# A change to a kernel

A Trainium2 kernel in raw Bass. Each change is traced through the code before it is run; then its result is given, and at the end why.

## The inputs

From the reference program:

~~~python
D_MODEL = 1024
BATCH = 1
SEQ = 256
DEPTH = 1
N_META = 16
S5_GROUP = 16
S5_GROUPS = 32
S5_WIDTH = S5_GROUP * S5_GROUPS
S5_STATE = 64
DT_MIN = 0.001
DT_MAX = 0.1
HG_HEADS = 4
HG_HEAD_DIM = 128
HG_WIDTH = HG_HEADS * HG_HEAD_DIM
CHUNK = 64
N_BRANCH = 2
IN_WIDTH = S5_WIDTH + 4 * HG_WIDTH + N_BRANCH * D_MODEL
IN_SPLITS = (S5_WIDTH, S5_WIDTH + HG_WIDTH, S5_WIDTH + 2 * HG_WIDTH,
             S5_WIDTH + 3 * HG_WIDTH, S5_WIDTH + 4 * HG_WIDTH)
N_EXPERTS = 32
TOP_K = 4
D_EXPERT = D_MODEL
SWIGLU_ALPHA = 1.702
SWIGLU_LIMIT = 7.0
MOE_BLOCK = 256
EPS = 1e-6
kernel_name = "hybrid_s5_hgrn2_moe_meta"
~~~

The reference program's inputs, by name, type and shape:

~~~text
x: float32 [1, 256, 1024]
meta_tokens: float32 [16, 1024]
norm1_gain: float32 [1, 1024]
w_in: float32 [1, 1024, 4608]
s5_lambda_re: float32 [1, 32, 64]
s5_lambda_im: float32 [1, 32, 64]
s5_log_dt: float32 [1, 32]
s5_b_re: float32 [1, 32, 64, 16]
s5_b_im: float32 [1, 32, 64, 16]
s5_c_re: float32 [1, 32, 16, 64]
s5_c_im: float32 [1, 32, 16, 64]
s5_d: float32 [1, 32, 16]
s5_w_glu: float32 [1, 512, 512]
hgrn_lb_logits: float32 [2, 512]
hgrn_norm_gain: float32 [1, 512]
w_branch_s5: float32 [1, 512, 1024]
w_branch_hgrn: float32 [1, 512, 1024]
w_out: float32 [1, 1024, 1024]
norm2_gain: float32 [1, 1024]
w_router: float32 [1, 1024, 32]
b_router: float32 [1, 32]
w_gate_up: float32 [1, 32, 1024, 2048]
b_gate_up: float32 [1, 32, 2048]
w_down: float32 [1, 32, 1024, 1024]
b_down: float32 [1, 32, 1024]
final_norm_gain: float32 [1024]
~~~

## The kernel

This version passes the check below. Parts that the changes do not touch are left out, as marked.

~~~python
from contextlib import ExitStack
import numpy as np
import concourse.bass as bass
from concourse import mybir
F32 = mybir.dt.float32
I32 = mybir.dt.int32
U32 = mybir.dt.uint32
ALU = mybir.AluOpType
ACT = mybir.ActivationFunctionType
AX = mybir.AxisListType.X
P = 128
META, SEQ = 16, 256
TOK = META + SEQ
D = 1024
KD = D // P
W5 = 512
KW = W5 // P
HEADS = 4
STATES = 32 * 64
ST = STATES // P
TT = SEQ // P
E = 32
TOPK = 4
LATE = 5
SLOTS = 64
EXTRA = 16
ITEMS = E + EXTRA
PIECES = 12
DOWN = PIECES - KD
PC = 2048
EPS = 1e-6
LIMIT = 7.0
LEVELS = [64, 32, 16, 8, 4, 2, 1]
MAGIC = 1.5 * 2.0 ** 23
TWO_PI = 6.2831850
GELU_C = 2 * 0.7978845608028654
C_ID, C_TRI, C_MASK = 0, P, 2 * P
C_T = C_MASK + len(LEVELS) * 64
C_IE = C_T + TOK
C_IS = C_IE + E
C_GC = C_IS + SLOTS
C_GB = C_GC + 2
C_PI = C_GB + 2
C_ALL = C_PI + 1
def shape_constants():
# ... lines 46 to 60 left out
    c[:, C_PI] = p
    return c
def build(nc, a, out):
    with ExitStack() as ctx:
        def sb(name, shape, dt=F32):
            return ctx.enter_context(nc.sbuf_tensor(name, shape, dt))
        def sem(name):
            return ctx.enter_context(nc.semaphore(name))
# ... lines 69 to 71 left out
        gates = sb("gates", [P, 2 * KD, SEQ])
        w_mix = sb("w_mix", [P, 10240])
        ones = sb("ones", [P, P])
        prow = sb("prow", [32, P])
        pcol = sb("pcol", [P, 32])
# ... lines 77 to 83 left out
        def at(t, lo, *dims):
            n = int(np.prod(dims))
            v = t[:, lo:lo + n]
            if len(dims) == 1:
                return v
            names = "abcd"[:len(dims)]
            return v.rearrange("p (%s) -> p %s" % (" ".join(names), " ".join(names)),
                               **{k: d for k, d in zip(names, dims)})
        ringf = ring[:, :, :].rearrange("p a b -> p (a b)")
# ... lines 93 to 113 left out
        NT = TOK
# ... lines 115 to 138 left out
        g5 = at(ringf, M0 + 2048, KW, SEQ)
        fT = at(ringf, M0 + 3072, KW, TOK)
        sg = at(ringf, M0 + 4160, KW, SEQ)
        bc = at(ringf, M0 + 5184, 1024)
        kc = at(ringf, M0 + 6208, 1024)
        dec = at(ringf, M0 + 7232, 1024)
        qk = at(ringf, M0 + 8256, 1024)
        stot = at(ringf, M0 + 9280, 8, P)
        tmpl = at(ringf, M0 + 10304, 8, 64)
        qe = at(ringf, M0 + 3072, 1024)
        kh = at(ringf, M0 + 10816, KW, 144)
        eb = at(ringf, M0 + 1024, 1024)
        khT = at(ringf, M0 + 4160, KW, P)
        khTm = ringf[0:META, M0 + 4672:M0 + 4672 + W5]
        st0 = at(ringf, M0 + 5184, KW, P)
        st1 = at(ringf, M0 + 5696, KW, P)
        o2 = at(ringf, M0 + 7232, 1024)
        yh = at(ringf, M0 + 8256, KW, SEQ)
        orn = at(ringf, M0 + 6208, 1024)
        w_out = at(ringf, 0, KD, D)
        mrg = xnT
        w_glu = at(w_mix, 0, KW, W5)
        w_b5 = at(w_mix, 2048, KW, D)
        w_bh = at(w_mix, 6144, KW, D)
        x2 = at(w_mix, 0, TT, D)
        x2T = at(w_mix, 2048, KD, SEQ)
        xgT = at(w_mix, 4096, KD, SLOTS)
        hT = at(w_mix, 4608, 4, 2, SLOTS)
        gt = at(w_mix, 5120, 512)
        sgm = at(w_mix, 5632, 512)
        up = at(w_mix, 6144, 512)
        ysl = at(w_mix, 6656, 512)
        ctr = at(w_mix, 7168, SEQ)
        pick = at(w_mix, 7424, TT, SLOTS)
        pickw = at(w_mix, 7552, TT, 2, SLOTS)
        ohb = at(w_mix, 7808, SLOTS)
        wrt = at(w_mix, 9472, KD, E)
        brt = w_mix[0:1, 9728:9728 + E]
        gatesf = gates[:, :, :].rearrange("p a b -> p (a b)")
        bgu = gatesf[:, 0:2 * D]
        bdn = gatesf[:, 2 * D:3 * D]
        fgain = gatesf[:, 3 * D:4 * D]
        ps = [ctx.enter_context(nc.psum_tensor(f"ps{i}", [P, 512], F32)) for i in range(8)]
        lg, ex, mask, slot, wt = ([rout[:, 64 * j + 32 * t:64 * j + 32 * t + E] for t in range(TT)] for j in range(5))
        mx = [rout[:, 320 + 8 * t:328 + 8 * t] for t in range(TT)]
        nmx = [rout[:, 336 + t:337 + t] for t in range(TT)]
        den = [rout[:, 338 + t:339 + t] for t in range(TT)]
        ixf = [rout[:, 340 + 4 * t:344 + 4 * t] for t in range(TT)]
        cnt, cx, first = (rout[0:E, 348 + j:349 + j] for j in range(3))
        neg = rout[0:E, 352:352 + P]
        oh = rout[0:E, 480:480 + ITEMS + 2]
        ohc = rout[0:E, 530:530 + ITEMS]
        j3 = rout[0:E, 578:626]
        half = rout[0:1, 626:628]
        slT = rout[0:E, 640:640 + SEQ]
        wtT = rout[0:E, 896:896 + SEQ]
        islot = at(rout, 1152, TT, ITEMS + 2)
        iwt = at(rout, 1256, TT, ITEMS + 2)
        s = {}
        for n in """consts xload0 xload1 meta rows s5rows bload cload glu_w branch5_w branchh_w out_w expert_rows
                    router_w router_b lastgain win0 win1 out_stored
                    ones_set xs_ready xs_free turned_x xnT_ready turned_m xmT_ready
                    rows_turned cols_ready s5rows_turned s5cols_ready s5r_exp s5r_ang s5r_sin s5r_v
                    bz_ready b_turned b_laid c_turned c_laid
                    proj proj_free bu bu_free ph rounded sines scanned xs5 y_add ysum ydone
                    gelu_in gelu_sig g5_ready glu_mm glu_sig f_sig q_sig og_sig f_ready logf
                    kq_ready decay_in decay_out level_in level_mm level_used diag_mm
                    eb_in eb_out kh_in kh_exp kh_ready kh_turned khT_ready st_mm st0_ready st1_ready stot_ready
                    qe_ready o_mm o2_ready ms_mm yh_ready y5_ready gate_sig br_mm br_free mrg_ready wo_mm
                    h_ready x2_ready x2_turned x2T_ready logit_mm logits_in exped mask_ready
                    rank_mm slot_ready tr_mm cnt_ready start_mm oh_ready item_mm items_ready idx_ready
                    rms_out ohb_used diag_ready inv_mm
                    pick_ready gathered xg_ready gate_in gate_sg h_done yT_ready
                    ct_mm ct_ready ysl_ready comb0 comb1 added0 added1 piece_used w_last
                    acol dch ach w_gate w_up pad_zero ohb_ready h_turned hT_ready  w_pickw var_in root_out""".split():
            s[n] = sem(n)
        landed = [sem(f"landed{i}") for i in range(PIECES)]
        x_d = a["x"].rearrange("b (t p) d -> p (b t) d", p=P)
        win_d = a["w_in"].rearrange("l (k p) n -> p (l k) n", p=P)
        gu_d = a["w_gate_up"].rearrange("l e (k p) n -> p (l e k) n", p=P)
        dn_d = a["w_down"].rearrange("l e (k p) n -> p (l e k) n", p=P)
        GROUPS = [0, 2, 1, 3, 4, 5, 6, 7, 8]
        NG = len(GROUPS)
        def up_piece(q, e, i):
            q.dma_start(ring[:, i:i + 1, :], gu_d[:, bass.ds(e * KD + i, 1), :]).then_inc(landed[i], 16)
        def down_piece(q, e, j, odd):
            q.dma_start(ring[:, bass.ds(odd * DOWN + (KD + j), 1), :].rearrange("p a (c n) -> p (a c) n", c=2),
                        dn_d[:, bass.ds(e * KD + 2 * j, 2), :]).then_inc(landed[KD + j], 16)
        block = ctx.enter_context(nc.Block())
        @block.sync
        def _(sp):
            for t in range(TT):
                sp.dma_start(x[:, t, :], x_d[:, t, :]).then_inc(s["xload%d" % t], 16)
            sp.dma_start(xm[:, :], a["meta_tokens"]).then_inc(s["meta"], 16)
            pr = lambda n, k: a[n].rearrange("l (k p) -> (l k) p", p=P)
            sp.dma_start(prow[0:8, :], pr("norm1_gain", 8)).then_inc(s["rows"], 16)
            sp.dma_start(prow[8:16, :], pr("norm2_gain", 8)).then_inc(s["rows"], 16)
            sp.dma_start(prow[16:24, :], pr("hgrn_lb_logits", 8)).then_inc(s["rows"], 16)
            sp.dma_start(prow[24:28, :], pr("hgrn_norm_gain", 4)).then_inc(s["rows"], 16)
            sp.dma_start(prow[28:32, :], a["s5_d"].rearrange("l (k g) h -> (l k) (g h)", k=4)).then_inc(s["rows"], 16)
            used = 0
            for n in range(NG):
                if n >= 2:
                    used += 3 if GROUPS[n - 2] == 3 else 4
                    sp.wait_ge(s["proj"], used)
                g = GROUPS[n]
                sp.dma_start(win[n % 2], win_d[:, :, g * 512:(g + 1) * 512]).then_inc(s["win%d" % (n % 2)], 16)
                if n == 2:
                    sp.dma_start(w_glu, a["s5_w_glu"].rearrange("l (k p) n -> p (l k) n", p=P)).then_inc(s["glu_w"], 16)
                if n == 4:
# ... lines 249 to 251 left out
            sp.wait_ge(s["proj"], 4 * NG - 1)
            sp.dma_start(w_out, a["w_out"].rearrange("l (k p) n -> p (l k) n", p=P)).then_inc(s["out_w"], 16)
            sp.wait_ge(s["br_mm"], 16)
            sp.dma_start(wrt, a["w_router"].rearrange("l (k p) n -> p (l k) n", p=P)).then_inc(s["router_w"], 16)
            sp.dma_start(brt, a["b_router"]).then_inc(s["router_b"], 16)
            for i in range(4, KD):
                up_piece(sp, 0, i)
            for j in range(DOWN):
                down_piece(sp, 0, j, 0)
            sp.wait_ge(s["mrg_ready"], 4)
            sp.dma_start(bgu[0:E, :], a["b_gate_up"].rearrange("l e n -> (l e) n")).then_inc(s["expert_rows"], 16)
            sp.dma_start(bdn[0:E, :], a["b_down"].rearrange("l e n -> (l e) n")).then_inc(s["expert_rows"], 16)
            sp.dma_start(fgain, a["final_norm_gain"].rearrange("(o n) -> o n", o=1).to_broadcast([P, D])).then_inc(s["lastgain"], 16)
            sp.wait_ge(s["wo_mm"], 4)
            for i in range(4):
                up_piece(sp, 0, i)
# ... lines 268 to 272 left out
            def expert_of(w):
                return sp.value_load(idx[0:1, bass.ds(w, 1)], min_val=0, max_val=E - 1)
            def load_up(v, e, landings):
                for i in range(KD):
                    if i < KD - 1:
                        sp.wait_ge(s["piece_used"], v * PIECES + i + (2 if i == KD - 2 else 1))
                    else:
                        sp.wait_ge(landed[KD], landings * 16)
                    up_piece(sp, e, i)
            def load_down(v, e):
                for j in range(DOWN):
                    if j == 0:
                        sp.wait_ge(s["piece_used"], (v + 1) * PIECES)
                    else:
                        sp.wait_ge(landed[KD + j], (v + 2) * 16)
                    down_piece(sp, e, j, v % 2)
# ... lines 289 to 301 left out
        def _(pool):
            nc.gpsimd.memset(ones[:, :], 1.0).then_inc(s["ones_set"], 1)
            pool.wait_ge(s["mrg_ready"], 4)
            for q in range(1, 4):
                nc.gpsimd.memset(ohb[32 * q:32 * q + 32, :], 0.0)
                nc.gpsimd.memset(bgu[32 * q:32 * q + 32, :], 0.0)
                last = nc.gpsimd.memset(bdn[32 * q:32 * q + 32, :], 0.0)
            last.then_inc(s["pad_zero"], 1)
        @block.scalar
        def _(act):
            n_ach = [0]
            def link(ins):
                n_ach[0] += 1
                ins.then_inc(s["ach"], 1)
                act.wait_ge(s["ach"], n_ach[0])
            def f(o, i, fn, **k):
                return nc.scalar.activation(o, i, fn, **k)
            act.dma_start(cst[:, :], a["shape_consts"]).then_inc(s["consts"], 16)
            act.dma_start(s5r[:, 0, :], a["s5_lambda_re"].rearrange("l (i g) p -> (l i) (g p)", g=2)).then_inc(s["s5rows"], 16)
# ... lines 321 to 326 left out
            def root(n, v):
                act.wait_ge(s["var_in"], n)
                f(v, v, ACT.Sqrt).then_inc(s["root_out"], 1)
# ... lines 330 to 339 left out
            def turns_of(i):
                if i >= 1:
                    act.wait_ge(s["rounded"], i)
                f(turns, steps, ACT.Identity, scale=s5c[:, 1, i:i + 1]).then_inc(s["ph"], 1)
            def sines_of(i):
                act.wait_ge(s["rounded"], i + 1)
                if i >= 2:
                    act.wait_ge(s["xs5"], i - 1)
                f(sinT[i % 2], frac[i % 2], ACT.Sin, scale=-TWO_PI)
                if i >= 1:
                    act.wait_ge(s["sines"], i)
                link(f(absf, frac[i % 2], ACT.Abs))
                f(cosT[i % 2], absf, ACT.Sin, scale=-TWO_PI, bias=zero_c[:, 1:2]).then_inc(s["sines"], 1)
            n_proj = [0]
            def proj_copy(dst, rows=P):
                n = n_proj[0]
                n_proj[0] += 1
                act.wait_ge(s["proj"], n + 1)
                f(dst, ps[n % 2][0:rows, 0:dst.free_size()], ACT.Copy).then_inc(s["proj_free"], 1)
# ... lines 359 to 369 left out
            def next_proj():
                d = dsts.pop(0)
                proj_copy(*d) if isinstance(d, tuple) else proj_copy(d)
# ... lines 373 to 406 left out
                next_proj()
            act.wait_ge(s["proj_free"], 4 * NG - 1)
            def gate_sigmoids(b):
                f(gates[:, 4 * b:4 * b + 4, :], gates[:, 4 * b:4 * b + 4, :], ACT.Sigmoid).then_inc(s["gate_sig"], 1)
            gate_sigmoids(0)
            gate_sigmoids(1)
            act.wait_ge(s["o_mm"], 1)
            for b in range(2):
                f(o2[:, 512 * b:512 * b + 512], ps[4 + b][:, :], ACT.Square).then_inc(s["o2_ready"], 1)
            act.wait_ge(s["ms_mm"], 1)
            f(rms[:, 0:8], ps[7][:, 0:8], ACT.Sqrt, scale=1.0 / P, bias=zero_c[:, 2:3]).then_inc(s["rms_out"], 1)
            gate_sigmoids(2)
            gate_sigmoids(3)
            root(4, small[:, 32:33])
            root(5, small[:, 33:34])
            act.wait_ge(s["logits_in"], TT)
            for t in range(TT):
                f(ex[t], lg[t], ACT.Exp, bias=nmx[t]).then_inc(s["exped"], 1)
            act.wait_ge(s["idx_ready"], 1)
            n_items = act.value_load(idx[0:1, ITEMS:ITEMS + 1], min_val=E, max_val=ITEMS)
            def combine_parts(w):
                act.wait_ge(s["ct_mm"], w + 1)
                f(ctr, ps[5][:, 0:SEQ], ACT.Copy).then_inc(s["ct_ready"], 1)
            with act.Fori(0, n_items) as w:
                combine_parts(w)
                act.wait_ge(s["gate_in"], w + 1)
                f(sgm, gt, ACT.Sigmoid, scale=1.702).then_inc(s["gate_sg"], 1)
                act.wait_ge(s["piece_used"], (w + 1) * PIECES)
                f(ysl, ps[2][:, :], ACT.Copy).then_inc(s["ysl_ready"], 1)
            combine_parts(n_items)
            root(6, small[:, 40:41])
            root(7, small[:, 41:42])
        @block.tensor
        def _(pe):
            def mm(o, l, r, start, stop):
                return nc.tensor.matmul(o, l, r, start=start, stop=stop, skip_group_check=True)
            def tr(o, i, n=P):
                return nc.tensor.transpose(o, i, ident[0:n, 0:n])
            pe.wait_ge(s["consts"], 16)
            pe.wait_ge(s["ones_set"], 1)
            pe.wait_ge(s["rows"], 80)
            tr(ps[6][:, 0:32], prow[:, :], 32).then_inc(s["rows_turned"], 1)
            for t in range(TT):
                pe.wait_ge(s["xs_ready"], t + 1)
                for k in range(KD):
                    last = tr(ps[2 * t + k // 4][:, (k % 4) * P:(k % 4 + 1) * P], (xs, xs2)[t][:, k * P:(k + 1) * P])
                last.then_inc(s["turned_x"], 1)
            pe.wait_ge(s["xs_ready"], 3)
            for k in range(KD):
                last = tr(ps[5][:, k * META:(k + 1) * META], xmn[:, k * P:(k + 1) * P], META)
            last.then_inc(s["turned_m"], 1)
            n_proj = [0]
            def proj_tile(n, m):
                g = GROUPS[n]
                if m == 0:
                    pe.wait_ge(s["win%d" % (n % 2)], 16 * (n // 2 + 1))
                q = n_proj[0]
                n_proj[0] += 1
                if q >= 2:
                    pe.wait_ge(s["proj_free"], q - 1)
                for k in range(KD):
                    if g == 3:
                        lo, hi = ((META, META + P), (META + P, TOK), (0, META))[m]
                        last = mm(ps[q % 2][0:hi - lo, :], xnT[:, k, lo:hi], win[n % 2][:, k, :], k == 0, k == KD - 1)
                    else:
                        lo = 0 if g in (0, 2) else META
                        last = mm(ps[q % 2][:, 0:TOK - lo], win[n % 2][:, k, m * P:(m + 1) * P], xnT[:, k, lo:TOK],
                                  k == 0, k == KD - 1)
                last.then_inc(s["proj"], 1)
            def bu(i):
                if i >= 2:
                    pe.wait_ge(s["bu_free"], i - 1)
                r = 32 * (i % 4)
                for c in range(2):
                    last = mm(ps[2 + 2 * (i % 2) + c][:, 0:TOK], blk[r:r + 32, c, i // 4, :], uT[r:r + 32, i // 4, :], True, True)
                last.then_inc(s["bu"], 1)
            def y_of(i):
                pe.wait_ge(s["xs5"], i + 1)
                r, t = 32 * (i % 4), i // 4
                o = ps[6 + t // 2][r:r + 32, (t % 2) * SEQ:(t % 2 + 1) * SEQ]
                mm(o, blk[:, 2, t, r:r + 32], xre[i % 2][:, META:TOK], True, False)
                mm(o, blk[:, 3, t, r:r + 32], xim[i % 2][:, META:TOK], False, True).then_inc(s["ysum"], 1)
            pe.wait_ge(s["xnT_ready"], 1)
            for m in range(3):
                proj_tile(0, m)
            pe.wait_ge(s["s5r_v"], 2)
            for j, row in enumerate((4, 5, 2, 3)):
                last = tr(ps[7][:, j * ST:(j + 1) * ST], s5r[:, row, :], ST)
            last.then_inc(s["s5rows_turned"], 1)
            proj_tile(0, 3)
            pe.wait_ge(s["bz_ready"], 1)
            for c in range(2):
                for t in range(4):
                    last = tr(ps[2 + c][:, t * P:(t + 1) * P], bz[:, c, t, :])
            last.then_inc(s["b_turned"], 1)
            for c in range(2):
                for t in range(4):
                    last = tr(ps[4 + c][:, t * P:(t + 1) * P], cz[:, c, t, :])
            last.then_inc(s["c_turned"], 1)
            tiles = [(n, m) for n in range(1, NG) for m in range(3 if GROUPS[n] == 3 else 4)]
            pe.wait_ge(s["b_laid"], 1)
            pe.wait_ge(s["proj_free"], 4)
            bu(0)
            pe.wait_ge(s["c_laid"], 1)
            bu(1)
            for i in range(ST):
                proj_tile(*tiles.pop(0))
                if i + 2 < ST:
                    bu(i + 2)
                y_of(i)
            for _ in range(2):
                proj_tile(*tiles.pop(0))
            pe.wait_ge(s["glu_w"], 16)
            pe.wait_ge(s["g5_ready"], 1)
            for m in range(KW):
                for k in range(KW):
                    last = mm(ps[6 + m // 2][:, (m % 2) * SEQ:(m % 2 + 1) * SEQ], w_glu[:, k, m * P:(m + 1) * P], g5[:, k, :],
                              k == 0 and m % 2 == 0, k == KW - 1)
            last.then_inc(s["glu_mm"], 1)
            for _ in range(3):
                proj_tile(*tiles.pop(0))
            pe.wait_ge(s["kh_ready"], 1)
            pe.wait_ge(s["glu_sig"], 1)
            for h in range(HEADS):
                tr(ps[6][0:META, h * P:(h + 1) * P], kh[:, h, 0:META])
                last = tr(ps[7][:, h * P:(h + 1) * P], kh[:, h, META:META + P])
            last.then_inc(s["kh_turned"], 1)
            pe.wait_ge(s["kq_ready"], 2)
# ... lines 535 to 557 left out
            pe.wait_ge(s["qe_ready"], 1)
            pe.wait_ge(s["st1_ready"], 1)
            pe.wait_ge(s["stot_ready"], 1)
            for h in range(HEADS):
                for c in range(TT):
                    j = 2 * h + c
                    o = ps[4 + j // 4][:, (j % 4) * P:(j % 4 + 1) * P]
                    mm(o, (st0, st1)[c][:, h, :], qe[:, j * P:(j + 1) * P], j % 4 == 0, False)
                    last = mm(o, v_a[:, c, h * P:(h + 1) * P], stot[:, j, :], False, j % 4 == 3)
            last.then_inc(s["o_mm"], 1)
            def branch(br, b):
                w, y = ((w_b5, y5), (w_bh, yh))[br]
                for j in range(2):
                    m = 2 * b + j
                    for k in range(KW):
                        last = mm(ps[4 * br + b][:, j * SEQ:(j + 1) * SEQ], w[:, k, m * P:(m + 1) * P], y[:, k, :],
                                  k == 0 and j == 0, k == KW - 1)
                    last.then_inc(s["br_mm"], 1)
            pe.wait_ge(s["branch5_w"], 16)
            pe.wait_ge(s["y5_ready"], 1)
            pe.wait_ge(s["proj_free"], 4 * NG - 1)
            pe.wait_ge(s["level_used"], 7)
            branch(0, 0)
            pe.wait_ge(s["o2_ready"], 2)
            for j in range(8):
                last = mm(ps[7][:, j:j + 1], o2[:, j * P:(j + 1) * P], ones[:, 0:1], j == 0, j == 7)
            last.then_inc(s["ms_mm"], 1)
            branch(0, 1)
            pe.wait_ge(s["diag_ready"], 1)
            for b in range(2):
                last = mm(ps[6 + b][:, :], ones[:, :], qe[:, 512 * b:512 * b + 512], True, True)
            last.then_inc(s["inv_mm"], 1)
            branch(0, 2)
            branch(0, 3)
            pe.wait_ge(s["branchh_w"], 16)
            pe.wait_ge(s["yh_ready"], 2)
            for b in range(4):
                branch(1, b)
            pe.wait_ge(s["out_w"], 16)
            for t in range(TT):
                for b in range(2):
                    for k in range(KD):
                        if t == 0 and b == 0 and k % 2 == 0:
                            pe.wait_ge(s["mrg_ready"], k // 2 + 1)
                        last = mm(ps[2 * t + b][:, :], mrg[:, k, t * P:(t + 1) * P], w_out[:, k, 512 * b:512 * b + 512],
                                  k == 0, k == KD - 1)
                    last.then_inc(s["wo_mm"], 1)
            for t in range(TT):
                pe.wait_ge(s["x2_ready"], t + 1)
                for k in range(KD):
                    last = tr(ps[4 + 2 * t + k // 4][:, (k % 4) * P:(k % 4 + 1) * P], x2[:, t, k * P:(k + 1) * P])
                last.then_inc(s["x2_turned"], 1)
            pe.wait_ge(s["router_w"], 16)
            pe.wait_ge(s["router_b"], 16)
            pe.wait_ge(s["x2T_ready"], TT)
            for k in range(KD):
                for t in range(TT):
                    mm(ps[t][:, 0:E], x2T[:, k, t * P:(t + 1) * P], wrt[:, k, :], k == 0, False)
            for t in range(TT):
                mm(ps[t][:, 0:E], ones[0:1, :], brt, False, True).then_inc(s["logit_mm"], 1)
            pe.wait_ge(s["mask_ready"], 1)
            mm(ps[0][:, 0:E], tri, mask[0], True, True)
            mm(ps[1][:, 0:E], tri, mask[1], True, False)
            mm(ps[1][:, 0:E], ones[:, :], mask[0], False, True)
            for t in range(TT):
                last = mm(ps[2][0:E, 0:1], mask[t], ones[:, 0:1], t == 0, t == TT - 1)
            last.then_inc(s["rank_mm"], 1)
            pe.wait_ge(s["slot_ready"], 1)
            for t in range(TT):
                tr(ps[3][0:E, t * P:(t + 1) * P], slot[t])
                last = tr(ps[3][0:E, (2 + t) * P:(3 + t) * P], wt[t])
            last.then_inc(s["tr_mm"], 1)
            pe.wait_ge(s["cnt_ready"], 1)
            mm(ps[2][0:E, 1:2], tri[0:E, 0:E], cx, True, True)
            mm(ps[2][0:1, 2:3], ones[0:E, 0:1], cx, True, True).then_inc(s["start_mm"], 1)
            pe.wait_ge(s["oh_ready"], 1)
            for t in range(TT):
                o = ps[4 + t]
                mm(o[:, 0:ITEMS], slT[:, t * P:(t + 1) * P], oh[:, 0:ITEMS], True, False)
                mm(o[:, 0:ITEMS], neg, ohc, False, True)
                mm(o[:, 64:64 + ITEMS], wtT[:, t * P:(t + 1) * P], oh[:, 0:ITEMS], True, True)
            mm(ps[6][0:1, 0:ITEMS], cst[0:E, C_PI:C_PI + 1], oh[:, 0:ITEMS], True, True).then_inc(s["item_mm"], 1)
            pe.wait_ge(s["expert_rows"], 32)
            def gather(w):
                pe.wait_ge(s["pick_ready"], w + 1)
                for k in range(KD):
                    for t in range(TT):
                        last = mm(ps[3][:, k * SLOTS:(k + 1) * SLOTS], x2[:, t, k * P:(k + 1) * P], pick[:, t, :],
                                  k == 0 and t == 0, t == TT - 1)
                last.then_inc(s["gathered"], 1)
            def turn_last(w1):
                pe.wait_ge(s["w_pickw"], w1)
                pe.wait_ge(s["added1"], w1)
                for t in range(TT):
                    last = tr(ps[5][:, t * P:(t + 1) * P], pickw[:, t, :, :].rearrange("p a b -> p (a b)"))
                last.then_inc(s["ct_mm"], 1)
            def add_last(w):
                pe.wait_ge(s["ct_ready"], w + 1)
                pe.wait_ge(s["ysl_ready"], w + 1)
                pe.wait_ge(s["added0"], w + 1)
                for t, sm in ((0, "comb0"), (1, "comb1")):
                    for b in range(2):
                        hs = slice(SLOTS * b, SLOTS * (b + 1))
                        last = mm(ps[(6, 4)[t] + b][:, :], ctr[hs, t * P:(t + 1) * P], ysl[hs, :], True, True)
                    last.then_inc(s[sm], 1)
            pe.wait_ge(s["idx_ready"], 1)
            turn_last(1)
            gather(0)
            n_items = pe.value_load(idx[0:1, ITEMS:ITEMS + 1], min_val=E, max_val=ITEMS)
            n_pairs = pe.value_load(idx[0:1, ITEMS + 2:ITEMS + 3], min_val=E // 2, max_val=ITEMS // 2)
            def item(w, odd):
                pe.wait_ge(s["h_done"], w + 1)
                pe.wait_ge(s["ohb_ready"], w + 1)
                for k in range(-1, KD):
                    if k == 0:
                        pe.wait_ge(s["xg_ready"], w + 1)
                    if k >= 0:
                        pe.wait_ge(landed[k], 16 * (w + 1))
                    lhs, wk = (ohb, bgu) if k < 0 else (xgT[:, k, :], ring[:, k, :])
                    wv = wk.rearrange("p (h f g) -> p g h f", h=2, g=2)
                    for g in range(2):
                        for h in range(2):
# ... lines 680 to 684 left out
                for c in range(4):
                    last = tr(ps[3][:, c * P:(c + 1) * P], up[:, c * P:(c + 1) * P])
                last.then_inc(s["h_turned"], 1)
                for h in range(2):
                    last = mm(ps[2][SLOTS * h:SLOTS * (h + 1), :], ohb, bdn[:, 512 * h:512 * h + 512], True, False)
                last.then_inc(s["ohb_used"], 1)
                pe.wait_ge(s["hT_ready"], w + 1)
                for k in range(KD):
# ... lines 693 to 695 left out
                    for h in range(2):
                        last = mm(ps[2][SLOTS * h:SLOTS * (h + 1), :], hT[:, k % 4, k // 4, :],
                                  wv[:, 512 * h:512 * h + 512],
                                  False, k == KD - 1)
                    if k % 2 == 1:
                        last.then_inc(s["piece_used"], 1)
# ... lines 702 to 708 left out
        def _(dve):
            n_dch = [0]
            V = nc.vector
            def link(ins):
                n_dch[0] += 1
                ins.then_inc(s["dch"], 1)
                dve.wait_ge(s["dch"], n_dch[0])
            def tt(o, i0, i1, op):
                return V.tensor_tensor(out=o, in0=i0, in1=i1, op=op)
            def ts(o, i, s1, s2, op0, op1=None):
                return V.tensor_scalar(o, i, s1, s2, op0, op1) if op1 is not None else V.tensor_scalar(o, i, s1, None, op0)
            def stt(o, i0, sc, i1, op0, op1):
                return V.scalar_tensor_tensor(out=o, in0=i0, scalar=sc, in1=i1, op0=op0, op1=op1)
            def wide(col, n):
                return col.unsqueeze(2).to_broadcast([col.shape[0], col.shape[1], n])
            MU, AD, SU = ALU.mult, ALU.add, ALU.subtract
            V.memset(zero_c[:, 0:1], 0.0)
# ... lines 726 to 752 left out
            R = lambda j: s5r[:, j, :]
# ... lines 754 to 808 left out
            def fraction(i):
                dve.wait_ge(s["ph"], i + 1)
                if i >= 2:
                    dve.wait_ge(s["sines"], i - 1)
                link(ts(rnd, turns, MAGIC, None, AD))
                stt(frac[i % 2], rnd, MAGIC, turns, SU, SU).then_inc(s["rounded"], 1)
# ... lines 815 to 879 left out
            chunk = ((0, META), (META, META + P), (META + P, TOK))
            one = ones[:, 0:1]
            dve.wait_ge(s["ones_set"], 1)
            for h in range(HEADS):
                for lo, hi in chunk:
# ... lines 885 to 890 left out
            def level_decay(n):
                m = LEVELS[n]
                if n >= 1:
                    dve.wait_ge(s["level_in"], n)
                b = bc.rearrange("p (c m) -> p c m", m=2 * m)
                d = dec.rearrange("p (c m) -> p c m", m=2 * m)
                mid = b[:, :, m - 1:m].to_broadcast([P, 1024 // (2 * m), m])
                tt(d[:, :, 0:m], mid, b[:, :, 0:m], SU)
                tt(d[:, :, m:2 * m], b[:, :, m:2 * m], mid, SU).then_inc(s["decay_in"], 1)
# ... lines 900 to 933 left out
                    level_decay(n + 1)
                if n == 1:
                    dve.wait_ge(s["kh_turned"], 1)
                    V.tensor_copy(khTm, ps[6][0:META, :])
                    V.tensor_copy(khT, ps[7][:, :].rearrange("p (a n) -> p a n", a=4)).then_inc(s["khT_ready"], 1)
                if n >= 1:
                    level_sum(n - 1)
            level_sum(len(LEVELS) - 1)
            dve.wait_ge(s["st_mm"], 1)
            link(V.tensor_copy(st0, ps[6][:, :].rearrange("p (a n) -> p a n", a=4)))
            for h in range(HEADS):
                last = stt(st1[:, h, :], st0[:, h, :], eb[:, h * SEQ + P - 1:h * SEQ + P], ps[7][:, h * P:(h + 1) * P], MU, AD)
            last.then_inc(s["st1_ready"], 1)
            for b in range(2):
                dve.wait_ge(s["o2_ready"], b + 1)
                tt(orn[:, 512 * b:512 * b + 512], ps[4 + b][:, :], ogT[:, 2 * b:2 * b + 2, :].rearrange("p a b -> p (a b)"), MU)
            def merge(br, b):
                dve.wait_ge(s["gate_sig"], 2 * br + 2)
                dve.wait_ge(s["br_mm"], 8 * br + 2 * b + 2)
                return tt((mrg[:, 2 * b:2 * b + 2, 0:SEQ], gates[:, KD + 2 * b:KD + 2 * b + 2, :])[br],
                          ps[4 * br + b][:, :].rearrange("p (a n) -> p a n", a=2),
                          gates[:, br * KD + 2 * b:br * KD + 2 * b + 2, :], MU)
            link(merge(0, 0))
            dve.wait_ge(s["rms_out"], 1)
            link(V.reciprocal(rms[:, 8:16], rms[:, 0:8]))
            tt(qe.rearrange("p (a n) -> p a n", a=8), wide(rms[:, 8:16], P), ident.unsqueeze(1).to_broadcast([P, 8, P]), MU)\
                .then_inc(s["diag_ready"], 1)
            merge(0, 1)
            dve.wait_ge(s["inv_mm"], 1)
            for b in range(2):
                tt(yh[:, 2 * b:2 * b + 2, :], orn[:, 512 * b:512 * b + 512].rearrange("p (a n) -> p a n", a=2),
                   ps[6 + b][:, :].rearrange("p (a n) -> p a n", a=2), MU).then_inc(s["yh_ready"], 1)
            for b in range(2, 4):
                merge(0, b)
            for b in range(4):
                link(merge(1, b))
                tt(mrg[:, 2 * b:2 * b + 2, 0:SEQ], mrg[:, 2 * b:2 * b + 2, 0:SEQ], gates[:, KD + 2 * b:KD + 2 * b + 2, :], AD)\
                    .then_inc(s["mrg_ready"], 1)
            for t in range(TT):
                for b in range(2):
                    dve.wait_ge(s["wo_mm"], 2 * t + b + 1)
                    last = tt(x[:, t, 512 * b:512 * b + 512], ps[2 * t + b][:, :], x[:, t, 512 * b:512 * b + 512], AD)
                link(last)
                link(V.tensor_tensor_reduce(x2[:, t, :], x[:, t, :], x[:, t, :], 1.0, 0.0, MU, AD, small[:, 32 + t:33 + t]))
                ts(small[:, 32 + t:33 + t], small[:, 32 + t:33 + t], 1.0 / D, EPS, MU, AD).then_inc(s["var_in"], 1)
                dve.wait_ge(s["root_out"], 4 + t)
                link(V.reciprocal(small[:, 34 + t:35 + t], small[:, 32 + t:33 + t]))
                ts(x2[:, t, :], x[:, t, :], small[:, 34 + t:35 + t], None, MU).then_inc(s["x2_ready"], 1)
            for t in range(TT):
                dve.wait_ge(s["x2_turned"], t + 1)
                for b in range(2):
                    last = tt(x2T[:, 4 * b:4 * b + 4, t * P:(t + 1) * P], ps[4 + 2 * t + b][:, :].rearrange("p (a n) -> p a n", a=4),
                              wide(gain2[:, 4 * b:4 * b + 4], P), MU)
                last.then_inc(s["x2T_ready"], 1)
            both = range(TT)
            dve.wait_ge(s["logit_mm"], TT)
            link([V.tensor_copy(lg[t], ps[t][:, 0:E]) for t in both][-1])
            link([V.max(mx[t], lg[t]) for t in both][-1])
            for t in both:
                ts(nmx[t], mx[t][:, 0:1], -1.0, None, MU).then_inc(s["logits_in"], 1)
            link([V.max_index(ix[:, t, :], mx[t], lg[t]) for t in both][-1])
            link([V.tensor_copy(ixf[t], ix[:, t, 0:TOPK]) for t in both][-1])
            link([ts(mask[t], iota_e, ixf[t][:, 0:1], None, ALU.is_equal) for t in both][-1])
            for k in range(1, TOPK):
                last = [stt(mask[t], iota_e, ixf[t][:, k:k + 1], mask[t], ALU.is_equal, AD) for t in both][-1]
                if k < TOPK - 1:
                    link(last)
            last.then_inc(s["mask_ready"], 1)
            dve.wait_ge(s["mask_ready"], 1)
            dve.wait_ge(s["exped"], TT)
            link([tt(ex[t], ex[t], mask[t], MU) for t in both][-1])
            link([V.tensor_reduce(den[t], ex[t], AX, AD) for t in both][-1])
            link([V.reciprocal(den[t], den[t]) for t in both][-1])
            for t in both:
                ts(wt[t], ex[t], den[t], None, MU)
            dve.wait_ge(s["rank_mm"], 1)
            link([stt(slot[t], mask[t], 4096.0, ps[t][:, 0:E], MU, AD) for t in both][-1])
            for t in both:
                last = ts(slot[t], slot[t], -4096.0, None, AD)
            last.then_inc(s["slot_ready"], 1)
            link(V.tensor_copy(cnt, ps[2][0:E, 0:1]))
            link(ts(cx, cnt, float(SLOTS), None, ALU.is_gt))
            for j in (2, 3):
                ins = stt(cx, cnt, float(SLOTS * j), cx, ALU.is_gt, AD)
                if j == 2:
                    link(ins)
            ins.then_inc(s["cnt_ready"], 1)
            V.memset(neg, -float(SLOTS))
            V.memset(ohc[:, 0:E], 0.0)
            V.memset(oh[:, ITEMS:ITEMS + 2], 0.0)
            V.memset(islot[:, :, ITEMS:ITEMS + 2], 0.0)
            V.memset(iwt[:, :, ITEMS:ITEMS + 2], 0.0)
            V.tensor_copy(oh[:, 0:E], ident[0:E, 0:E])
            dve.wait_ge(s["start_mm"], 1)
            link(V.tensor_copy(first, ps[2][0:E, 1:2]))
# ... lines 1029 to 1051 left out
            def picks(w):
                for t in range(TT):
                    last = ts(pick[:, t, :], iota_s, islot[:, t, bass.ds(w, 1)], None, ALU.is_equal)
                return last
            def take_gathered(w):
                dve.wait_ge(s["gathered"], w + 1)
                tt(xgT, ps[3][:, :].rearrange("p (a n) -> p a n", a=KD), wide(gain2, SLOTS), MU).then_inc(s["xg_ready"], 1)
            def add_item(w, t):
                dve.wait_ge(s[("comb0", "comb1")[t]], w + 1)
                for b in range(2):
                    last = tt(x[:, t, 512 * b:512 * b + 512], ps[(6, 4)[t] + b][:, :], x[:, t, 512 * b:512 * b + 512], AD)
                last.then_inc(s[("added0", "added1")[t]], 1)
            def expert_of(w):
                return V.tensor_copy(ohb[0:E, :], oh[:, bass.ds(w, 1)].to_broadcast([E, SLOTS]))
            picks(0).then_inc(s["pick_ready"], 1)
            V.memset(ysl, 0.0).then_inc(s["ysl_ready"], 1)
# ... lines 1068 to 1072 left out
            with dve.Fori(0, n_items) as w:
# ... lines 1074 to 1091 left out
                last.then_inc(s["w_pickw"], 1)
                dve.wait_ge(s["ohb_used"], w + 1)
                expert_of(w + 1).then_inc(s["ohb_ready"], 1)
                take_gathered(w + 1)
# ... lines 1096 to 1105 left out
_INS = ["x", "meta_tokens", "norm1_gain", "w_in", "s5_lambda_re", "s5_lambda_im", "s5_log_dt", "s5_b_re",
        "s5_b_im", "s5_c_re", "s5_c_im", "s5_d", "s5_w_glu", "hgrn_lb_logits", "hgrn_norm_gain", "w_branch_s5",
        "w_branch_hgrn", "w_out", "norm2_gain", "w_router", "b_router", "w_gate_up", "b_gate_up", "w_down",
        "b_down", "final_norm_gain"]
def kernel(**inputs):
    import concourse.bacc as bacc
    from concourse.bass_utils import run_bass_kernel_spmd
    nc = bacc.Bacc("TRN2", target_bir_lowering=False, num_devices=1)
    arrays = {n: np.ascontiguousarray(inputs[n]) for n in _INS}
    arrays["shape_consts"] = shape_constants()
    feeds, views = {}, {}
    for n, v in arrays.items():
        feeds[f"in_{n}"] = v
        views[n] = nc.dram_tensor(f"in_{n}", v.shape, mybir.dt.from_np(v.dtype), kind="ExternalInput").ap()
    out = nc.dram_tensor("out_0", (1, SEQ, D), F32, kind="ExternalOutput").ap()
    build(nc, views, out)
    r = run_bass_kernel_spmd(nc, [feeds], core_ids=[0])
    return r.results[0]["out_0"]
~~~

## The check

Each version is built for the chip and then run in the instruction-level simulator with its race detector on. The run must end, and the outputs must be finite and agree with the reference within bounds. A version can fail by a data race, a semaphore race, a deadlock, NaN or inf, wrong values, a read of memory that it has not written, or a refusal by the build. The simulator fills memory that was never written with NaN and refuses most reads of bytes that still belong to an earlier tile.

## Change 1, to the kernel above

~~~diff
--- before.py
+++ after.py
@@ -174,6 +174,7 @@
         ohb = at(w_mix, 7808, SLOTS)
         wrt = at(w_mix, 9472, KD, E)
         brt = w_mix[0:1, 9728:9728 + E]
+        lgq = at(w_mix, 9760, TT, P)
         gatesf = gates[:, :, :].rearrange("p a b -> p (a b)")
         bgu = gatesf[:, 0:2 * D]
         bdn = gatesf[:, 2 * D:3 * D]
@@ -207,7 +208,7 @@
                     qe_ready o_mm o2_ready ms_mm yh_ready y5_ready gate_sig br_mm br_free mrg_ready wo_mm
                     h_ready x2_ready x2_turned x2T_ready logit_mm logits_in exped mask_ready
                     rank_mm slot_ready tr_mm cnt_ready start_mm oh_ready item_mm items_ready idx_ready
-                    rms_out ohb_used diag_ready inv_mm
+                    rms_out ohb_used parts_mm parts_ready diag_ready inv_mm
                     pick_ready gathered xg_ready gate_in gate_sg h_done yT_ready
                     ct_mm ct_ready ysl_ready comb0 comb1 added0 added1 piece_used w_last
                     acol dch ach w_gate w_up pad_zero ohb_ready h_turned hT_ready  w_pickw var_in root_out""".split():
@@ -442,8 +443,12 @@
                 return nc.tensor.matmul(o, l, r, start=start, stop=stop, skip_group_check=True)
             def tr(o, i, n=P):
                 return nc.tensor.transpose(o, i, ident[0:n, 0:n])
+            def keep_warm(n):
+                for _ in range(n):
+                    mm(ps[7][:, 0:P], ones[:, :], ones[:, :], True, True)
+            pe.wait_ge(s["ones_set"], 1)
+            keep_warm(56)
             pe.wait_ge(s["consts"], 16)
-            pe.wait_ge(s["ones_set"], 1)
             pe.wait_ge(s["rows"], 80)
             tr(ps[6][:, 0:32], prow[:, :], 32).then_inc(s["rows_turned"], 1)
             for t in range(TT):
@@ -486,6 +491,7 @@
                 o = ps[6 + t // 2][r:r + 32, (t % 2) * SEQ:(t % 2 + 1) * SEQ]
                 mm(o, blk[:, 2, t, r:r + 32], xre[i % 2][:, META:TOK], True, False)
                 mm(o, blk[:, 3, t, r:r + 32], xim[i % 2][:, META:TOK], False, True).then_inc(s["ysum"], 1)
+            keep_warm(16)
             pe.wait_ge(s["xnT_ready"], 1)
             for m in range(3):
                 proj_tile(0, m)
@@ -593,28 +599,43 @@
             pe.wait_ge(s["yh_ready"], 2)
             for b in range(4):
                 branch(1, b)
-            pe.wait_ge(s["out_w"], 16)
-            for t in range(TT):
-                for b in range(2):
-                    for k in range(KD):
-                        if t == 0 and b == 0 and k % 2 == 0:
-                            pe.wait_ge(s["mrg_ready"], k // 2 + 1)
-                        last = mm(ps[2 * t + b][:, :], mrg[:, k, t * P:(t + 1) * P], w_out[:, k, 512 * b:512 * b + 512],
-                                  k == 0, k == KD - 1)
-                    last.then_inc(s["wo_mm"], 1)
-            for t in range(TT):
+            def times_w_out(t, b):
+                for k in range(KD):
+                    if t == 0 and b == 0 and k % 2 == 0:
+                        pe.wait_ge(s["mrg_ready"], k // 2 + 1)
+                    last = mm(ps[2 * t + b][:, :], mrg[:, k, t * P:(t + 1) * P], w_out[:, k, 512 * b:512 * b + 512],
+                              k == 0, k == KD - 1)
+                last.then_inc(s["wo_mm"], 1)
+            def turn_x2(t):
                 pe.wait_ge(s["x2_ready"], t + 1)
                 for k in range(KD):
                     last = tr(ps[4 + 2 * t + k // 4][:, (k % 4) * P:(k % 4 + 1) * P], x2[:, t, k * P:(k + 1) * P])
                 last.then_inc(s["x2_turned"], 1)
+            def logit_parts(t):
+                pe.wait_ge(s["x2T_ready"], t + 1)
+                o = [ps[t][E * q:E * (q + 1), 0:P] for q in range(4)]
+                for k in range(KD):
+                    mm(o[k % 4], wrt[:, k, :], x2T[:, k, t * P:(t + 1) * P], k < 4, 4 <= k < KD and k % 4 > 0)
+                mm(o[0], brt, ones[0:1, :], False, True).then_inc(s["parts_mm"], 1)
+            def turn_logits(t):
+                pe.wait_ge(s["parts_ready"], t + 1)
+                tr(ps[4 + 2 * t][:, 0:P], lgq[:, t, :]).then_inc(s["logit_mm"], 1)
+            pe.wait_ge(s["out_w"], 16)
+            times_w_out(0, 0)
+            times_w_out(0, 1)
+            times_w_out(1, 0)
+            turn_x2(0)
+            times_w_out(1, 1)
             pe.wait_ge(s["router_w"], 16)
             pe.wait_ge(s["router_b"], 16)
-            pe.wait_ge(s["x2T_ready"], TT)
-            for k in range(KD):
-                for t in range(TT):
-                    mm(ps[t][:, 0:E], x2T[:, k, t * P:(t + 1) * P], wrt[:, k, :], k == 0, False)
-            for t in range(TT):
-                mm(ps[t][:, 0:E], ones[0:1, :], brt, False, True).then_inc(s["logit_mm"], 1)
+            logit_parts(0)
+            keep_warm(16)
+            turn_x2(1)
+            turn_logits(0)
+            keep_warm(8)
+            logit_parts(1)
+            turn_logits(1)
+            keep_warm(28)
             pe.wait_ge(s["mask_ready"], 1)
             mm(ps[0][:, 0:E], tri, mask[0], True, True)
             mm(ps[1][:, 0:E], tri, mask[1], True, False)
@@ -622,6 +643,7 @@
             for t in range(TT):
                 last = mm(ps[2][0:E, 0:1], mask[t], ones[:, 0:1], t == 0, t == TT - 1)
             last.then_inc(s["rank_mm"], 1)
+            keep_warm(5)
             pe.wait_ge(s["slot_ready"], 1)
             for t in range(TT):
                 tr(ps[3][0:E, t * P:(t + 1) * P], slot[t])
@@ -630,6 +652,7 @@
             pe.wait_ge(s["cnt_ready"], 1)
             mm(ps[2][0:E, 1:2], tri[0:E, 0:E], cx, True, True)
             mm(ps[2][0:1, 2:3], ones[0:E, 0:1], cx, True, True).then_inc(s["start_mm"], 1)
+            keep_warm(22)
             pe.wait_ge(s["oh_ready"], 1)
             for t in range(TT):
                 o = ps[4 + t]
@@ -638,6 +661,7 @@
                 mm(o[:, 64:64 + ITEMS], wtT[:, t * P:(t + 1) * P], oh[:, 0:ITEMS], True, True)
             mm(ps[6][0:1, 0:ITEMS], cst[0:E, C_PI:C_PI + 1], oh[:, 0:ITEMS], True, True).then_inc(s["item_mm"], 1)
             pe.wait_ge(s["expert_rows"], 32)
+            keep_warm(16)
             def gather(w):
                 pe.wait_ge(s["pick_ready"], w + 1)
                 for k in range(KD):
@@ -969,25 +993,40 @@
                 link(merge(1, b))
                 tt(mrg[:, 2 * b:2 * b + 2, 0:SEQ], mrg[:, 2 * b:2 * b + 2, 0:SEQ], gates[:, KD + 2 * b:KD + 2 * b + 2, :], AD)\
                     .then_inc(s["mrg_ready"], 1)
-            for t in range(TT):
-                for b in range(2):
-                    dve.wait_ge(s["wo_mm"], 2 * t + b + 1)
-                    last = tt(x[:, t, 512 * b:512 * b + 512], ps[2 * t + b][:, :], x[:, t, 512 * b:512 * b + 512], AD)
-                link(last)
+            def add_mixers(t, b):
+                dve.wait_ge(s["wo_mm"], 2 * t + b + 1)
+                return tt(x[:, t, 512 * b:512 * b + 512], ps[2 * t + b][:, :], x[:, t, 512 * b:512 * b + 512], AD)
+            def second_norm(t):
                 link(V.tensor_tensor_reduce(x2[:, t, :], x[:, t, :], x[:, t, :], 1.0, 0.0, MU, AD, small[:, 32 + t:33 + t]))
                 ts(small[:, 32 + t:33 + t], small[:, 32 + t:33 + t], 1.0 / D, EPS, MU, AD).then_inc(s["var_in"], 1)
                 dve.wait_ge(s["root_out"], 4 + t)
                 link(V.reciprocal(small[:, 34 + t:35 + t], small[:, 32 + t:33 + t]))
                 ts(x2[:, t, :], x[:, t, :], small[:, 34 + t:35 + t], None, MU).then_inc(s["x2_ready"], 1)
-            for t in range(TT):
+            def take_x2T(t):
                 dve.wait_ge(s["x2_turned"], t + 1)
                 for b in range(2):
                     last = tt(x2T[:, 4 * b:4 * b + 4, t * P:(t + 1) * P], ps[4 + 2 * t + b][:, :].rearrange("p (a n) -> p a n", a=4),
                               wide(gain2[:, 4 * b:4 * b + 4], P), MU)
                 last.then_inc(s["x2T_ready"], 1)
+            def take_parts(t):
+                dve.wait_ge(s["parts_mm"], t + 1)
+                V.tensor_copy(lgq[:, t, :], ps[t][:, 0:P]).then_inc(s["parts_ready"], 1)
+            def sum_parts(t):
+                dve.wait_ge(s["logit_mm"], t + 1)
+                return V.tensor_reduce(lg[t], ps[4 + 2 * t][:, 0:P].rearrange("p (q e) -> p e q", q=4), AX, AD)
+            add_mixers(0, 0)
+            link(add_mixers(0, 1))
+            second_norm(0)
+            add_mixers(1, 0)
+            take_x2T(0)
+            link(add_mixers(1, 1))
+            second_norm(1)
+            take_parts(0)
+            take_x2T(1)
+            sum_parts(0)
+            take_parts(1)
+            link(sum_parts(1))
             both = range(TT)
-            dve.wait_ge(s["logit_mm"], TT)
-            link([V.tensor_copy(lg[t], ps[t][:, 0:E]) for t in both][-1])
             link([V.max(mx[t], lg[t]) for t in both][-1])
             for t in both:
                 ts(nmx[t], mx[t][:, 0:1], -1.0, None, MU).then_inc(s["logits_in"], 1)
~~~

### Trace

1. The hunks in order:
   - `lgq = at(w_mix, 9760, TT, P)`: a new SBUF view, columns 9760 to 10015 of `w_mix`.
   - Two new semaphores, `parts_mm` and `parts_ready`.
   - `keep_warm(n)`: n matmuls of ones by ones into `ps[7][:, 0:P]`. 56 run at the start, with the `ones_set` wait moved ahead of `consts`.
   - `keep_warm(16)` ahead of the `xnT_ready` wait.
   - PE tail: w_out products, x2 transposes and logits are reordered. Logits become four quadrant sums in `ps[t]`, copied to `lgq`, then transposed into `ps[4 + 2 * t]`. `keep_warm(16)`, `(8)` and `(28)` stand between.
   - `keep_warm(5)`, `(22)` and `(16)` in the routing phase, into `ps[7]`.
   - DVE: the two loops become an interleaved sequence with `take_parts` and `sum_parts`, and the old `logit_mm` wait for TT goes.

2. Space and contents of `lgq`. `w_mix` has 10240 columns, and 9760 + 256 = 10016 fits. `brt` ends at 9728 + 32 = 9760, so the two touch without overlap. `w_bh` covers 6144 to 10239 and shares these bytes; its last readers are the `branch(1, b)` matmuls. DVE writes `lgq` only after `parts_mm`, issued by PE much later, and each `merge(1, b)` has waited on `br_mm`. `lgq[:, t, :]` is filled whole, 128 partitions by 128 columns, before `turn_logits` reads it behind `parts_ready`.

3. The early `keep_warm(56)`. Its operand `ones` is written by `nc.gpsimd.memset(ones[:, :], 1.0)`, and `pe.wait_ge(s["ones_set"], 1)` now stands directly ahead of it. The printed transposes that follow write `ps[0]` to `ps[3]`, `ps[5]` and `ps[6]`. Apart from the warm-ups, the next printed writer of `ps[7]` is the `s5r` transpose, on PE itself, and the Trainium skill's tensor-engine page states that matmuls start and complete in program order. The same ordering covers the 16 ahead of `xnT_ready`.

4. Are the quadrant sums legal and correctly accumulated? `o[q]` is `ps[t][32q:32q+32, 0:128]`, K is 128 and M is 32. For k = 0 to 3, `start` is true, each in its own quadrant. The PSUM page gives the zero region as bank × quadrants written, so no start clears another sum. For k = 4 to 7 the sums accumulate, and `brt` (K = 1) adds to quadrant 0 with stop. `sum_parts` reads the transposed tile as `(q e)` and reduces over q, giving all eight k terms plus the bias. Start partitions 0, 32, 64 and 96 match the positions `y_of` already uses for its outputs. Values are right if the inputs are.

5. Could the new order deadlock?
   - PE runs w_out tiles (0,0), (0,1) and (1,0), so `wo_mm` = 3, then `turn_x2(0)` waits `x2_ready` ≥ 1.
   - DVE needs `wo_mm` 1 and 2, then `root_out` ≥ 4 from `root(4, ...)`, then raises `x2_ready` to 1.
   - DVE `add_mixers(1, 0)` needs 3, already met. `take_x2T(0)` needs `x2_turned` 1, then `add_mixers(1, 1)` needs `wo_mm` 4, which PE gives after `turn_x2(0)`.
   - `logit_parts(0)` needs `x2T_ready` 1 and raises `parts_mm`. `turn_x2(1)` needs `x2_ready` 2 from `second_norm(1)`.
   - DVE `take_parts(0)` needs `parts_mm` 1 and `take_x2T(1)` needs `x2_turned` 2, both met.
   - `logit_parts(1)` needs `x2T_ready` 2, and the rest follows in sequence. No cycle appears.

6. PSUM banks of the reordered tail.
   - `turn_x2(0)` writes `ps[4]` and `ps[5]`. Their readers `merge(1, 0)` and `merge(1, 1)` lie behind `mrg_ready` ≥ 4, which `times_w_out(0, 0)` waits for at k = 6.
   - `logit_parts(0)` writes `ps[0]`, read by `add_mixers(0, 0)`, which finished before `x2_ready` and hence before `x2T_ready` 1.
   - `turn_logits(0)` writes `ps[4]`, read by `take_x2T(0)`; the wait on `x2T_ready` ≥ 1 inside `logit_parts(0)` covers it.
   - `turn_logits(1)` writes `ps[6]`; its previous reader `take_x2T(1)` is covered by `x2T_ready` ≥ 2.

7. `keep_warm` in the tail, taken call by call against `ps[7]`.
   - `keep_warm(16)` after `logit_parts(0)`: the last reader of `ps[7]` is `merge(1, 3)`, covered by `mrg_ready` ≥ 4.
   - Next comes `turn_x2(1)`: `tr(ps[4 + 2 * t + k // 4][:, (k % 4) * P:...]`. With t = 1, k = 0 to 3 go to `ps[6]` and k = 4 to 7 go to `ps[7]`. For k = 4 the columns are 0 to 127.
   - Then `turn_logits(0)` waits `parts_ready` ≥ 1, and `keep_warm(8)` writes `ps[7][:, 0:128]`, the very columns of k = 4.

8. Does anything make DVE finish reading `ps[7]` before those eight matmuls? The reader is `take_x2T(1)`, b = 1: `ps[4 + 2 * t + b]` = `ps[7]`, all 512 columns. DVE order is `second_norm(1)`, `take_parts(0)`, `take_x2T(1)`. The `parts_ready` increment that PE needs comes from `take_parts(0)`, ahead of the read. `take_x2T(1)` itself waits `x2_turned` ≥ 2, which PE raises with the last transpose of `turn_x2(1)`, before `keep_warm(8)`. The increment that follows the read, `x2T_ready` = 2, is waited for only in `logit_parts(1)`, after `keep_warm(8)`. Nothing orders the read with the overwrite.

9. Timing of that overlap. On the `x2_turned` increment, DVE first reads `ps[6]` (b = 0) and then `ps[7]`. PE meanwhile has one transpose and then the eight matmuls, with `parts_ready` very likely met already. The ones product, 128.0 everywhere, would probably replace the transposed x2 for k = 4 of tile 1, so logits of tokens 128 to 255 would also be wrong. The PSUM page calls a TensorE write against a VectorE read of one bank × quadrant a collision.

10. Remaining warm-ups. `keep_warm(28)` follows `logit_parts(1)`, so `x2T_ready` 2 is already seen. The 5, 22 and 16 later ones meet no printed pending reader of `ps[7]`; `item` is partly left out, but its matmuls come later on the same engine. The DVE chain `link(sum_parts(1))` stands before `V.max`, as the old copies did.

11. Weighing. The one fault is the unordered pair of `keep_warm(8)` writing `ps[7][:, 0:128]` and `take_x2T(1)` reading it. The missing order holds on every schedule, and the race detector should meet it before output values are compared. Wrong values would be the second effect. The forecast is a data race.

Verdict before the run: it fails with a data race (chance of passing: 3 in 100).

### Result

The version failed with a data race.

~~~text
PsumBankConflict: PSUM bank conflict (core 0): DVE READ(ps7) and the earlier PE WRITE(ps7) both use PSUM bank 7, partitions 0-31, and nothing orders them: the earlier instruction is PE instruction #729 and engine DVE is only synchronized with PE instructions through #720.
Prior Instruction I-1783 :  PE Matmult out=[dt.float32@ps7_set:[[512, 128], [1, 128]]] in=[dt.float32@ones_set:[[128, 128], [1, 128]], dt.float32@ones_set:[[128, 128], [1, 128]]] start_tensor_calc=True stop_tensor_calc=True tile_size=(128, 128) tile_position=(0, 0) 
Current Instruction I-2941 : DVE TensorTensor out=[dt.float32@w_mix_set+3200:[[10240, 128], [256, 4], [1, 128]]] in=[dt.float32@ps7_set:[[512, 128], [1, 512]], dt.float32@pcol_set+12:[[32, 128], [1, 4], [0, 128]]] op=AluOpType.mult  update:S[x2T_ready]++1
~~~

## Trying a fix

Step 8 found it: DVE READ(ps7) is `take_x2T(1)`, I-2941 with `update:S[x2T_ready]`; PE instruction #729, beyond #720, is from `keep_warm(8)`. That call needs a bank without a pending reader: `ps[0]`, whose reader `take_parts(0)` precedes `parts_ready` 1, avoids a new wait.

~~~diff
--- before.py
+++ after.py
@@ -444,7 +444,7 @@
             def tr(o, i, n=P):
                 return nc.tensor.transpose(o, i, ident[0:n, 0:n])
-            def keep_warm(n):
+            def keep_warm(n, bank=7):
                 for _ in range(n):
-                    mm(ps[7][:, 0:P], ones[:, :], ones[:, :], True, True)
+                    mm(ps[bank][:, 0:P], ones[:, :], ones[:, :], True, True)
             pe.wait_ge(s["ones_set"], 1)
             keep_warm(56)
@@ -633,5 +633,5 @@
             turn_x2(1)
             turn_logits(0)
-            keep_warm(8)
+            keep_warm(8, 0)
             logit_parts(1)
             turn_logits(1)
~~~

`turn_logits(0)` has waited for `parts_ready` 1, so DVE has finished with `ps[0]` before the eight matmuls. The next use of that bank is PE's rank product, which starts afresh, and DVE reads it only after `rank_mm`. `ps[7]` then keeps the transposed x2 for `take_x2T(1)`, and `keep_warm(28)` stands behind `x2T_ready` 2. No wait or count changes. The risk left is a second fault in the reordered logits or in left-out lines. Chance of passing: 90 in 100.

The patched version passed the check.

The pass confirms that the eight warm-ups can use `ps[0]` beside `take_x2T(1)`, and that the reordered quadrant sums give right values in the simulator; the patched version was not run on a chip. The patch cures the fault. It adds no wait, keeps all the warm-ups and the new order, and gives up only the shared scratch bank for that one call. The printed lines show no second place to mend.

## Why change 1 failed

The rule that decides the case, from the message and the Trainium skill's PSUM page alike, is that PE and DVE accesses to one bank and quadrant need an order, whichever columns they touch. Before the change no warm-up existed to write `ps[7]` there.

A chip could go wrong here too (not run): that page says that two such accesses at the same time raise `PSUM_COLLISION` and spoil reads, and a warm-up that runs before the read destroys unread data.

The trace in hindsight. The forecast was right, by the real cause. Steps 7 and 8 decided it, and they hold.

Step 9 rested partly on a guess about timing. The message lists the PE write as the earlier instruction, so in that run the simulator took the overwrite before the read. Wrong logits for tokens 128 to 255 remain likely and not run, since the check stopped first. The patched version supports the accounts in steps 4 and 5 of the quadrant sums and the wait order, as far as a simulator pass can.

To carry over. When dummy matmuls are added between interleaved stages, check at each call that every earlier access to the scratch PSUM bank by another engine is ordered before it, by a wait on PE for an increment that comes after that access has finished.
